# A change to a kernel

A Trainium2 kernel in raw Bass. Each change is traced through the code before it is run; then its result is given, and at the end why.

## The inputs

From the reference program:

~~~python
D_MODEL = 1024
BATCH = 1
SEQ = 512
DEPTH = 1
DEC_BATCH = 8
DEC_SEQ = 1
PAST_LEN = 4096
PAGE_SIZE = 128
PLE_DIM = 256
N_HEADS = 16
QK_NOPE = 64
QK_ROPE = 32
V_HEAD = 64
Q_LORA = 384
KV_LORA = 256
ROPE_THETA = 10000.0
ATTN_SCALE = (QK_NOPE + QK_ROPE) ** -0.5
Q_BLOCK = 128
C_CONV = 512
CONV_WIDTH = 31
CONV_STATE = CONV_WIDTH - 1
N_GROUPS = 4
EXPERTS_PER_GROUP = 8
N_EXPERTS = N_GROUPS * EXPERTS_PER_GROUP
TOP_K = 2
D_EXPERT = 256
MOE_BLOCK = 128
DN_ALPHA = (2 * DEPTH) ** 0.25
DN_BETA = (8 * DEPTH) ** -0.25
LN_EPS = 1e-5
RMS_EPS = 1e-6
NEG_INF = -1e30
OFF_KV = Q_LORA
OFF_KR = OFF_KV + KV_LORA
OFF_CONV = OFF_KR + QK_ROPE
OFF_GA = OFF_CONV + 2 * C_CONV
OFF_GB = OFF_GA + D_MODEL
D_IN = OFF_GB + D_MODEL
IN_OFFSETS = (OFF_KV, OFF_KR, OFF_CONV, OFF_GA, OFF_GB)
kernel_name = "hybrid_conv_mla_hiermoe_deepnorm_step"
~~~

The reference program's inputs, by name, type and shape:

~~~text
x_prompt: float32 [1, 512, 1024]
x_sample: float32 [8, 1, 1024]
cache_ckv: float32 [1, 320, 128, 256]
cache_krope: float32 [1, 320, 128, 32]
state_conv: float32 [1, 8, 30, 512]
page_table: int32 [8, 32]
p_prompt: float32 [1, 1, 512, 256]
p_sample: float32 [1, 8, 1, 256]
w_in: float32 [1, 1024, 3744]
q_norm_g: float32 [1, 384]
w_uq: float32 [1, 384, 1536]
kv_norm_g: float32 [1, 256]
w_uk: float32 [1, 256, 16, 64]
w_uv: float32 [1, 256, 16, 64]
w_o_attn: float32 [1, 1024, 1024]
w_dw: float32 [1, 31, 512]
b_dw: float32 [1, 512]
conv_ln_g: float32 [1, 512]
conv_ln_b: float32 [1, 512]
w_pw2: float32 [1, 512, 1024]
w_out: float32 [1, 1024, 1024]
ln1_g: float32 [1, 1024]
ln1_b: float32 [1, 1024]
w_group: float32 [1, 1024, 4]
w_router: float32 [1, 1024, 32]
w_gate: float32 [1, 32, 1024, 256]
w_up: float32 [1, 32, 1024, 256]
w_down: float32 [1, 32, 256, 1024]
ln2_g: float32 [1, 1024]
ln2_b: float32 [1, 1024]
w_ple_gate: float32 [1, 1024, 1024]
w_ple_proj: float32 [1, 256, 1024]
ple_norm_g: float32 [1, 1024]
~~~

## The kernel

This version passes the check below. Parts that the changes do not touch are left out, as marked.

~~~python
from contextlib import ExitStack
import numpy as np
import concourse.bass as bass
from concourse import mybir
F32 = mybir.dt.float32
I32 = mybir.dt.int32
U32 = mybir.dt.uint32
ALU = mybir.AluOpType
ACT = mybir.ActivationFunctionType
AX = mybir.AxisListType
P = 128
D = 1024
NPR = 512
NS = 8
T = NPR + NS
TH = T // 2
# ... lines 17 to 22 stand in the diff
KC = CC // P
CW = 31
NA = KKV + 1 + KQ + 2 * KC
B_CKV, B_KR, B_CQ, B_CA, B_CB = 0, KKV, KKV + 1, KKV + 1 + KQ, KKV + 1 + KQ + KC
PAIRW = 2 * KQ * P + 2 * KKV * P + 2 * KVL
PAGE, NPAGES = 128, 32
NPOOL = 5 * NS * NPAGES // 4
NEXP, NGRP, EPG, DE = 32, 4, 8, 256
CAP = 64
EPAIRS = NEXP // 2
OVB = 2 * T // CAP
SLOTS = (NEXP + OVB) * CAP
# ... lines 35 to 41 stand in the diff
H_X2, H_PLE, H_STEPS, HA_STEPS = 10, 11, 14, 6
SCALE = float((NOPE + ROPE) ** -0.5)
ALPHA = float(2.0 ** 0.25)
LN_EPS, RMS_EPS = 1e-5, 1e-6
# ... lines 46 to 63 left out
A_HT = 12480
# ... lines 65 to 71 left out
A_KT = A_QT + 4 * T
# ... lines 73 to 75 left out
A_KRING = A_PT + 2 * 2048
# ... lines 77 to 81 left out
A_ERING = A_PAIR
# ... lines 83 to 85 left out
A_PC = A_WUV + 2048
A_PTS = A_PC + 512
# ... lines 88 to 98 left out
A_XG = A_MIX
# ... lines 100 to 109 left out
A_F = A_W0
ARENA = max(A_END1, A_W0 + 2 * EW)
def decoder_layer(nc, a, o):
    ctx = ExitStack()
    with ctx:
        def sb(name, shape, dt=F32):
            return ctx.enter_context(nc.sbuf_tensor(name, shape, dt))
        def sem(name):
            return ctx.enter_context(nc.semaphore(name))
        arena = sb("arena", [P, ARENA])
        ps = ctx.enter_context(nc.psum_tensor("ps", [P, 8, 512], F32))
# ... lines 121 to 124 left out
        pages = sb("pages", [1, NS * NPAGES], I32)
        eps = sb("eps", [P, 2])
        ident, ones, utri, maskw = con[:, CI:CI + P], con[:, C1:C1 + P], con[:, CU:CU + P], con[:, CM:CM + 512]
        xT = at(A_XT, KD * T).rearrange("p (k t) -> p k t", k=KD)
        hT = at(A_HT, NA * T).rearrange("p (b t) -> p b t", b=NA)
# ... lines 130 to 140 left out
        def take(n):
            small[0] += n
            return at(small[0] - n, n)
# ... lines 144 to 151 left out
        kT = at(A_KT, 4 * NPR).rearrange("p (s x t) -> p s x t", s=2, x=2)
        vv = at(A_V, 2 * NPR).rearrange("p (s j v) -> p s j v", s=2, j=4)
        vf = at(A_V, 2 * NPR).rearrange("p (s n) -> p s n", s=2)
# ... lines 155 to 157 left out
        mx = sb("mx", [P, 2, 4])
        nb = sb("nb", [P, 2, 4])
        rs = sb("rs", [P, 2, 4])
        rr = sb("rr", [P, 2, 4])
        def sqc(c):
            return at(A_S + c * T, T)
        kring = at(A_KRING, 2 * 3072).rearrange("p (s n) -> p s n", s=2)
# ... lines 165 to 174 stand in the diff
        pc = at(A_PC, 512).rearrange("p (s n) -> p s n", s=2)
        pts = at(A_PTS, 512).rearrange("p (s n) -> p s n", s=2)
        olat = at(A_OLAT, 256)
        olT = at(A_OLT, 512).rearrange("p (c r n) -> p c r n", c=KKV, r=2)
        ckvs = take(KVL)[0:NS]
        pnT = take(P)[0:NS]
        assert small[0] <= A_END1
        sm = sb("sm", [P, 8])
        rsum = sb("rsum", [P, 20])
        pnm = sb("pnm", [P, NS])
        er = at(A_ERING, 2 * 20 * P).rearrange("p (s k m) -> p s k m", s=2, k=20)
# ... lines 186 to 208 left out
        ms, ms2, ohs, pos, ef, gx, gg = (by_tile(n) for n in (32, 32, 32, 32, 2, 4, 4))
# ... lines 210 to 216 left out
        slotu = sb("slotu", [P, 2, TILES], U32)
# ... lines 218 to 220 left out
        tokrow = at(A_X1T + 512, P)[0:SLOTS // P]
        idx = sb("idx", [P, SLOTS // P], U32)
        idc = sb("idc", [P, 2], U32)
        wx = [at(A_W0, 2 * EW).rearrange("p (x n) -> p x n", x=2), at(A_W1, 2 * EW).rearrange("p (x n) -> p x n", x=2)]
        xg = at(A_XG, 2 * D).rearrange("p (s n) -> p s n", s=2)
# ... lines 226 to 232 left out
        fb = at(A_F, 10 * D).rearrange("p (s n) -> p s n", s=10)
        fbT = at(A_F + 9 * D, D).rearrange("p (k n) -> p k n", k=KD)
        zrow = at(A_MIX, P)[0:SLOTS // P]
        x1d = nc.dram_tensor("x1_scratch", (T, D), F32, kind="Internal").ap()
        ybd = nc.dram_tensor("y_scratch", (SLOTS, D), F32, kind="Internal").ap()
        tokd = nc.dram_tensor("token_of_slot", (SLOTS, 1), F32, kind="Internal").ap()
        s_con = sem("s_con")
# ... lines 240 to 254 left out
        s_kf = sem("s_kf")
# ... lines 256 to 267 left out
        s_ta = sem("s_ta")
        s_td = sem("s_td")
        s_o = sem("s_o")
        s_ot = sem("s_ot")
# ... lines 272 to 277 stand in the diff
        s_sqc = sem("s_sqc")
        s_d = sem("s_d")
        s_da = sem("s_da")
        s_dd = sem("s_dd")
        s_sk = sem("s_sk")
        s_ske = sem("s_ske")
        s_rnd = sem("s_rnd")
        s_pcx = sem("s_pcx")
        s_pt = sem("s_pt")
        s_pte = sem("s_pte")
        s_ov = sem("s_ov")
# ... lines 289 to 308 left out
        s_tl = sem("s_tl")
# ... lines 310 to 318 left out
        s_own = sem("s_own")
        class Moe:
            def __init__(self, n):
                self.ic = sem(n + "ic")
                self.xg = [sem(n + "xga"), sem(n + "xgb")]
# ... lines 324 to 331 left out
                self.y = sem(n + "y")
                self.ya = sem(n + "ya")
                self.yd = sem(n + "yd")
                self.yw = [sem(n + "ywa"), sem(n + "ywb")]
# ... lines 336 to 341 stand in the diff
            sp.dma_start(con[:], a["con"]).then_inc(s_con, 16)
            sp.dma_start(xT[:, 0:4], a["xT"][:, 0:4]).then_inc(s_x, 16)
            sp.dma_start(w1[:, 0], a["w1"][0]).then_inc(s_w1[0], 16)
            sp.dma_start(xT[:, 4:8], a["xT"][:, 4:8]).then_inc(s_x, 16)
            sp.dma_start(w1[:, 1], a["w1"][1]).then_inc(s_w1[1], 16)
            sp.dma_start(rq, a["rope"][0]).then_inc(s_con, 16)
            sp.dma_start(rc, a["rope"][1]).then_inc(s_con, 16)
            sp.dma_start(rsn, a["rope"][2]).then_inc(s_con, 16)
            sp.dma_start(vec[:], a["vec"]).then_inc(s_con, 16)
            sp.dma_start(pages[:], a["pages"]).then_inc(s_con, 16)
            sp.dma_start(exs[:], a["state"]).then_inc(s_con, 16)
# ... lines 353 to 360 left out
            sp.dma_start(tokd.rearrange("(q p) o -> q (p o)", p=P), zrow[:]).then_inc(s_z, 16)
            with sp.Fori(1, PAIRS // 2) as i:
                for s in range(2):
                    sp.wait_ge(s_g, 4 * (2 * i + s - 1))
                    sp.dma_start(pw[:, s], a["wpair"][bass.ds(2 * i + s, 1)].rearrange("a p n -> (a p) n")
                                 ).then_inc(s_pw[s], 16)
            sp.wait_ge(s_nrm, N_NRM)
            sp.dma_start(o["ckv"], hT[:, B_CKV:B_CKV + KKV, :]).then_inc(s_out, 16)
            sp.dma_start(o["krope"], hT[64:96, B_KR, :]).then_inc(s_out, 16)
# ... lines 370 to 394 stand in the diff
            sp.wait_ge(s_z, 16)
            sp.dma_start(wuv[:], a["wuv"]).then_inc(s_wuv, 16)
# ... lines 397 to 406 stand in the diff
                    sp.sem_inc(s_own, 1)
                    v_pages(r, g, g)
# ... lines 409 to 414 stand in the diff
            for s in range(2):
                sp.dma_start(wo[:, s], a["wo"][s]).then_inc(s_wo[s], 16)
            sp.wait_ge(s_out, 64)
            sp.dma_start(wbig[:], a["w_out"]).then_inc(s_wb, 16)
            sp.dma_start(rw[:], a["w_rt"]).then_inc(s_wb, 16)
            with sp.Fori(1, KD // 2) as i:
                for s in range(2):
                    sp.wait_ge(s_b, 2 * i + s - 1)
                    sp.dma_start(wo[:, s], a["wo"][bass.ds(2 * i + s, 1)].rearrange("a p k m -> (a p) k m")
                                 ).then_inc(s_wo[s], 16)
            sp.wait_ge(s_mt, KD)
            sp.dma_start(x1[:, 0:4], a["x"][0:NPR].rearrange("(t p) n -> p t n", p=P)).then_inc(s_wb, 16)
            sp.dma_start(x1[0:NS, 4], a["x"][NPR:T]).then_inc(s_wb, 16)
            sp.dma_start(lnr[:], a["lnrows"][:, 0:2]).then_inc(s_wb, 16)
# ... lines 429 to 432 left out
            for t in range(TILES):
                sp.wait_ge(s_fd, FD * (t + 1))
                sp.dma_start(x1d[t * P:t * P + ROWS[t]], x1[0:ROWS[t], t]).then_inc(s_x1, 16)
# ... lines 436 to 438 left out
            sp.dma_start(ln2r[:], a["lnrows"][:, 2:4]).then_inc(s_plw, 16)
            sp.wait_ge(s_r, R_STEPS)
            sp.dma_start(pgr[:], a["lnrows"][:, 4]).then_inc(s_plw, 16)
# ... lines 442 to 450 left out
            with sp.If(flag > 0):
                with sp.Fori(0, OVB // 2) as i:
                    sp.wait_ge(s_ovr, i + 1)
                    sp.sem_inc(s_own, 1)
# ... lines 455 to 460 left out
            for t in range(TILES):
                sp.wait_ge(s_hd, H_STEPS * (t + 1))
                sp.dma_start(o["y"][t * P:t * P + ROWS[t]], fb[0:ROWS[t], 6 + t % 2]).then_inc(s_yo[t % 2], 16)
# ... lines 464 to 467 left out
        def _(pe):
            mm = nc.tensor.matmul
            tr = nc.tensor.transpose
# ... lines 471 to 485 left out
            pe.wait_ge(s_con, 112)
# ... lines 487 to 498 left out
            def gen_q(p, s, x, n):
                if x == 0:
                    pe.wait_ge(s_pw[s], 16 * n)
                    if isinstance(p, int) and p == 0:
                        pe.wait_ge(s_nrm, N_NRM)
# ... lines 504 to 534 left out
            def scores(p, s, x):
                hh = 2 * p + x
                if x == 0:
                    pe.wait_ge(s_gd, 6 * p + 5)
                    pe.wait_ge(s_ga, 4 * p + 4)
                    if isinstance(p, int) and p == 0:
                        pe.wait_ge(s_kf, 4)
# ... lines 542 to 567 left out
            def values(p, s):
# ... lines 569 to 574 left out
                y.then_inc(s_o, 1)
# ... lines 576 to 599 left out
            pe.wait_ge(s_gd, 6 * PAIRS)
# ... lines 601 to 617 left out
            pe.wait_ge(s_ln, LN_STEPS)
            pe.wait_ge(s_sqc, 2 * KC + 1)
            def unit(r, jj, u):
                s, slot = jj % 2, u % 2
                if u == 0:
                    pe.wait_ge(s_er[s], 32 * r + 16 * (jj // 2 + 1))
                    pe.wait_ge(s_da, 1 + 8 * r + 2 * jj)
                elif u == 1:
# ... lines 626 to 628 left out
                w0, n = ((0, KD), (KD, KC), (KD + KC, KD))[u]
                for k in range(n):
                    for h in range(2):
                        mov = aT[:, k] if u == 1 else xT[:, k]
                        y = mm(ps[:, 2 * slot + h, 0:TH], er[:, s, w0 + k], mov[:, h * TH:(h + 1) * TH],
                               start=(k == 0), stop=(k == n - 1))
                y.then_inc(s_d, 1)
# ... lines 636 to 664 stand in the diff
                pe.wait_ge(s_on, 1 + r)
                pe.sem_inc(s_own, 1)
                for bb in range(4):
# ... lines 668 to 682 stand in the diff
                        y = mm(ps[32 * bb:32 * bb + 32, 7, 0:KVL], pts[:, s, u * P + 32 * bb:u * P + 32 * bb + 32],
                               kk[:, bb, u], start=False, stop=(g == 15 and u == 1))
                y.then_inc(s_ov, 1)
            def o_turn(r):
                pe.wait_ge(s_on, 1 + r + 1)
                for c in range(KKV):
                    y = tr(ps[:, 6, c * P:(c + 1) * P], olat[:, c * P:(c + 1) * P], ident)
                y.then_inc(s_pt, 1)
            def round_(r):
                for half in range(2):
                    for q in range(6):
                        unit(r, 2 * half + q // 3, q % 3)
                        lo, hi = (16 * q) // 6, (16 * (q + 1)) // 6
                        for g in range(lo, hi):
                            if half == 0:
                                k_step(r, g)
# ... lines 699 to 704 stand in the diff
                o_turn(r)
            pe.sem_inc(s_d, 4)
            pe.sem_inc(s_ov, 2)
            with pe.Fori(0, 2) as r:
                round_(r)
            pe.wait_ge(s_wuv, 16)
            pe.wait_ge(s_pte, 1 + 36)
            for hd in range(HEADS):
                x = hd % 2
                for c in range(KKV):
                    y = mm(ps[64 * x:64 * x + 64, 4, (hd // 2) * NS:(hd // 2 + 1) * NS],
# ... lines 716 to 720 left out
            pe.wait_ge(s_ot, PAIRS)
# ... lines 722 to 738 left out
            def turn_x1(t):
                n = ROWS[t]
                pe.wait_ge(s_fd, FD * (t + 1))
# ... lines 742 to 753 left out
            pe.wait_ge(s_mt, KD)
            for t in range(TILES):
                n, s = ROWS[t], t % 2
                if t >= 2:
                    pe.wait_ge(s_fd, FD * (t - 2) + 1)
# ... lines 759 to 770 left out
            mm(ps[:, 7, 256:288], ones, pf[:, TILES], start=True, stop=True).then_inc(s_rp, 1)
            pe.wait_ge(s_tl, 16)
            tr(ps[:, 6, 0:SLOTS // P], tokrow[:, :], ident[0:SLOTS // P, 0:SLOTS // P]).then_inc(s_rp, 1)
            def experts(m, p, n, w, xslot, wwait, credit=0):
                pe.wait_ge(m.xg[xslot], 16 * n)
# ... lines 776 to 845 left out
        def _(act):
# ... lines 847 to 856 left out
            av(tmp[64:128, 0], hT[0:64, B_KR], ACT.Copy).then_inc(s_kro, 1)
            act.wait_ge(s_ini, N_INI)
            act.wait_ge(s_ss, 1)
            av(tmph[:, 1], ps[:, 4:6, 0:TH], ACT.Sqrt, bias=eps[:, 0:1], scale=1.0 / KVL).then_inc(s_rt, 1)
            act.wait_ge(s_ss, 2)
            av(tmph[:, 2], ps[:, 6:8, 0:TH], ACT.Sqrt, bias=eps[:, 0:1], scale=1.0 / QL).then_inc(s_rt, 1)
            for c in range(KC):
                av(hT[:, B_CB + c], hT[:, B_CB + c], ACT.Sigmoid).then_inc(s_u, 1)
# ... lines 865 to 867 left out
            def out_k(p, s):
                act.wait_ge(s_g, 4 * p + 2)
                for x in range(2):
                    av(kT[0:64, s, x], ps[64 * x:64 * x + 64, 0, :], ACT.Copy).then_inc(s_ga, 1)
# ... lines 872 to 879 left out
            def out_p(p, x):
                hh = 2 * p + x
                if not (isinstance(p, int) and p == 0):
                    act.wait_ge(s_o, p)
# ... lines 884 to 887 left out
            def pair(p, s, last=False):
# ... lines 889 to 898 left out
                act.wait_ge(s_o, p + 1)
# ... lines 900 to 910 left out
            pair(PAIRS - 2, 0)
            pair(PAIRS - 1, 1, last=True)
# ... lines 913 to 917 left out
            for c in range(KC):
                act.wait_ge(s_ln, 7 + c)
                av(aT[:, c], aT[:, c], ACT.Silu, bias=vec[:, VLB + c:VLB + c + 1],
# ... lines 921 to 926 stand in the diff
                    act.wait_ge(s_dd, 1 + 4 * r + jj)
                    av(sgh, ps[:, 0:2, 0:TH], ACT.Sigmoid).then_inc(s_da, 1)
# ... lines 929 to 946 stand in the diff
                                    act.wait_ge(s_pt, 18 * r + g)
                                av(pc[:, g % 2], S[:, g * 256:(g + 1) * 256], ACT.Exp, bias=sm[:, 1:2], scale=SCALE,
                                   accum_out=rsum[:, g:g + 1]).then_inc(s_pcx, 1)
                    if half == 0:
                        act.wait_ge(s_sk, 17 * r + 17)
                        av(S[:, 4096:4097], ps[:, 4, 0:1], ACT.Copy).then_inc(s_ske, 1)
            act.wait_ge(s_os, 1)
            av(oT[:, :, NPR:T], ps[:, 4, 0:PAIRS * NS].rearrange("p (k b) -> p k b", k=PAIRS), ACT.Copy).then_inc(s_ose, 1)
# ... lines 955 to 962 left out
            for t in range(TILES):
                act.wait_ge(s_fd, FD * t + 4)
# ... lines 965 to 969 left out
            av(gg[:], gx[:], ACT.Exp).then_inc(s_ra, 1)
            act.wait_ge(s_r, R_EXP2)
            av(gf, gf, ACT.Exp).then_inc(s_ra, 1)
            def experts(m, p, xs, n, c=0):
# ... lines 974 to 978 left out
                if not (isinstance(n, int) and n == 0):
                    act.wait_ge(m.yw[xs], 16 * n)
                av(yb[:, xs, 0:512], ps[:, 6, :], ACT.Copy).then_inc(m.ya, 1)
# ... lines 982 to 984 left out
                rows = ybd[q * P:(q + 1) * P] if isinstance(q, int) else ybd[bass.ds(q * P, P)]
                act.dma_start(rows, yb[:, xs]).then_inc(m.yw[xs], 16)
# ... lines 987 to 993 left out
            with act.If(flag > 0):
                act.wait_ge(moe.yw[0], 16 * EPAIRS // 2)
                act.sem_inc(ovm.xa, 1)
                act.sem_inc(ovm.ya, 1)
                act.sem_inc(s_ovr, 1)
                with act.Fori(0, OVB // 2) as i:
                    experts(ovm, i, 0, 0, c=1)
                    act.wait_ge(ovm.yw[0], 16 * i + 16)
                    act.sem_inc(s_ovr, 1)
            with act.Else():
                act.wait_ge(moe.y, EPAIRS)
            for t in range(TILES):
# ... lines 1006 to 1013 left out
                av(fb[0:n, 5], ps[0:n, 0:2, :].rearrange("p h n -> p (h n)"), ACT.Sigmoid).then_inc(s_hsc, 1)
                act.wait_ge(s_hd, H_STEPS * t + H_PLE)
                av(fb[0:n, 8], fb[0:n, 5], ACT.Square, accum_out=rstd[0:n, 0:1]).then_inc(s_hsc, 1)
                act.wait_ge(s_hsc, HA_STEPS * t + 5)
                av(rstd[0:n, 1:2], rstd[0:n, 0:1], ACT.Sqrt, bias=eps[0:n, 0:1], scale=1.0 / D).then_inc(s_hsc, 1)
        @block.vector
        def _(dve):
# ... lines 1021 to 1025 left out
            v.memset(qlat, 0.0).then_inc(s_ini, 1)
            v.memset(qrs, 0.0).then_inc(s_ini, 1)
            dve.wait_ge(s_ht, KKV)
            h = hT[:, B_CKV:B_CKV + KKV]
            v.tensor_tensor(sq[:, 0:KKV], h, h, ALU.mult).then_inc(s_sq, 1)
            dve.wait_ge(s_ht, B_CQ + KQ)
            h = hT[:, B_CQ:B_CQ + KQ]
            v.tensor_tensor(sq[:, KKV:KKV + KQ], h, h, ALU.mult).then_inc(s_sq, 1)
            dve.wait_ge(s_con, 112)
            dve.wait_ge(s_kro, 1)
            kr = hT[64:128, B_KR]
            v.tensor_tensor(tmp[64:128, 0], tmp[64:128, 0], rsn[64:128], ALU.mult).then_inc(s_nrm, 1)
            v.tensor_tensor(kr, kr, rc[64:128], ALU.mult).then_inc(s_nrm, 1)
            dve.wait_ge(s_nrm, 2)
            v.tensor_tensor(kr, kr, tmp[64:128, 0], ALU.add).then_inc(s_nrm, 1)
# ... lines 1041 to 1061 left out
            def conv_s():
                e3 = exw.rearrange("p (b w) -> p b w", b=NS)
                for c in range(KC):
# ... lines 1065 to 1068 left out
                    v.tensor_reduce(aT[:, c, NPR:T], e3, AX.X, ALU.add).then_inc(s_sc, 1)
# ... lines 1070 to 1072 left out
            def out_q(p, s, x):
# ... lines 1074 to 1079 left out
                v.tensor_copy(dst, qT[64:128, s, x, NPR:T]).then_inc(s_gd, 1)
# ... lines 1081 to 1083 left out
            def out_lat(p):
                dve.wait_ge(s_g, 4 * p + 4)
                for x in range(2):
                    sl = slice(2 * p + x, 2 * p + x + 1) if isinstance(p, int) else bass.ds(2 * p + x, 1)
# ... lines 1088 to 1090 left out
            def masks(p, x):
# ... lines 1092 to 1094 left out
                for n, i in enumerate((0, 2, 1, 3)):
                    dve.wait_ge(s_s, 3 * hh + (1, 1, 2, 3)[n])
                    dve.sem_inc(s_own, 1)
# ... lines 1098 to 1109 left out
            def out_p(p, x):
                hh = 2 * p + x
                if not (isinstance(p, int) and p == 0):
                    dve.wait_ge(s_o, p)
# ... lines 1114 to 1167 left out
            v.tensor_copy(qrs[:, :, 0:HEADS], ps[0:32, 0, 0:P].rearrange("p (b h) -> p b h", b=NS)).then_inc(s_qc, 1)
            v.tensor_copy(ckvs, ps[0:NS, 1, 0:KVL]).then_inc(s_qc, 1)
            v.tensor_copy(krs[:], hT[64:96, B_KR, NPR:T]).then_inc(s_qc, 1)
# ... lines 1171 to 1180 left out
            dve.sem_inc(s_dd, 1)
            dve.sem_inc(s_on, 1)
            dve.sem_inc(s_pte, 1)
            dve.wait_ge(s_qc, 3)
            def gated(r, jj):
                dve.wait_ge(s_d, 4 + 12 * r + 3 * jj + 2)
                dve.wait_ge(s_da, 1 + 8 * r + 2 * jj + 1)
# ... lines 1188 to 1202 stand in the diff
                dve.wait_ge(s_pt, 18 * r + 1)
                v.tensor_copy(pnT, ps[0:NS, 6, 0:P]).then_inc(s_pte, 1)
                for g in range(16):
# ... lines 1206 to 1218 stand in the diff
                v.tensor_copy(olT[:, :, bass.ds(r, 1)].rearrange("p c a n -> p c (a n)"),
                              ps[:, 6, 0:256].rearrange("p (c n) -> p c n", c=KKV)).then_inc(s_pte, 1)
            def b_block(j, s):
                dve.wait_ge(s_b, j + 1)
                sl = slice(j, j + 1) if isinstance(j, int) else bass.ds(j, 1)
                if not (isinstance(j, int) and j == 0):
                    dve.wait_ge(s_mt, j)
                v.tensor_tensor(sgh, ps[:, 2 * s:2 * s + 2, 0:TH],
                                sigBh[:, sl].rearrange("p a h t -> p (a h) t"), ALU.mult).then_inc(s_bt, 1)
                dve.wait_ge(s_bt, j + 1)
                m = mixT[:, sl].rearrange("p a t -> p (a t)")
# ... lines 1230 to 1260 left out
            for t in range(TILES):
# ... lines 1262 to 1267 left out
                dve.wait_ge(s_fd, FD * t + 1)
# ... lines 1269 to 1345 left out
            def experts(m, p, xs, n, c=0):
# ... lines 1347 to 1353 left out
                if not (isinstance(n, int) and n == 0):
                    dve.wait_ge(m.yw[xs], 16 * n)
                v.tensor_copy(yb[:, xs, 512:1024], ps[:, 7, :]).then_inc(m.yd, 1)
# ... lines 1357 to 1362 left out
            with dve.If(flag > 0):
                dve.wait_ge(moe.yw[0], 16 * EPAIRS // 2)
                dve.sem_inc(ovm.xd, 1)
                dve.sem_inc(ovm.yd, 1)
# ... lines 1367 to 1371 left out
            for t in range(TILES):
                n, b = ROWS[t], H_STEPS * t
                dve.wait_ge(s_gt[t % 2][0], 16 * (t // 2 + 1))
                v.tensor_scalar(fb[0:n, t % 2], fb[0:n, t % 2], gates[0:n, 0, t:t + 1], None, ALU.mult).then_inc(s_hd, 1)
                dve.wait_ge(s_hd, b + 1)
                dve.wait_ge(s_gt[t % 2][1], 16 * (t // 2 + 1))
                v.scalar_tensor_tensor(out=fb[0:n, 8], in0=fb[0:n, 2 + t % 2], scalar=gates[0:n, 1, t:t + 1],
                                       in1=fb[0:n, t % 2], op0=ALU.mult, op1=ALU.add).then_inc(s_hd, 1)
# ... lines 1380 to 1386 left out
                v.tensor_tensor(fb[0:n, 5], fb[0:n, 5], ps[0:n, 2:4, :].rearrange("p h n -> p (h n)"),
# ... lines 1388 to 1393 left out
                y = fb[0:n, 6 + t % 2]
                v.scalar_tensor_tensor(out=y, in0=fb[0:n, 5], scalar=rstd[0:n, 1:2], in1=pgr[0:n], op0=ALU.mult,
                                       op1=ALU.mult).then_inc(s_hd, 1)
                dve.wait_ge(s_hd, b + 13)
# ... lines 1398 to 1424 stand in the diff
                q = p if c == 0 else EPAIRS + p
# ... lines 1426 to 1435 stand in the diff
            with pool.Fori(1, EPAIRS // 2) as i:
                for s in range(2):
                    gather(moe, 2 * i + s, s)
            pool.wait_ge(moe.xt, EPAIRS)
            flag = pool.value_load(ovi[0:1, 16:17], min_val=0, max_val=OVB)
            with pool.If(flag > 0):
                pool.sem_inc(ovm.xt, 1)
                with pool.Fori(0, OVB // 2) as i:
# ... lines 1444 to 1447 left out
            pool.wait_ge(moe.yw[0], 16 * EPAIRS // 2)
            pool.wait_ge(moe.yw[1], 16 * EPAIRS // 2)
            for t in range(TILES):
                n = ROWS[t]
# ... lines 1452 to 1458 stand in the diff
    con = np.zeros((P, NCON), np.float32)
    q = np.arange(P)
    con[:, CI:CI + P] = np.eye(P)
    con[:, C1:C1 + P] = 1.0
    con[:, CU:CU + P] = q[:, None] < q[None, :]
    con[:, CM + 384:CM + 512] = np.where(q[None, :] <= q[:, None], 0.0, NEG)
    con[:, CTHR:CTHR + 8] = CAP * np.arange(1, 9)
    con[:, CGID:CGID + 32] = np.arange(32) // EPG
    con[:, CEID:CEID + 32] = np.arange(32)
    con[:, CEB:CEB + 32] = CAP * np.arange(32)
# ... lines 1469 to 1476 left out
    half = ROPE // 2
# ... lines 1478 to 1489 left out
def laid_out(i):
# ... lines 1491 to 1494 left out
    kr = w_in[:, o_kr:o_kr + ROPE]
    krs = np.concatenate([kr[:, 16:], kr[:, :16]], 1)
# ... lines 1497 to 1506 left out
    ukt = np.zeros((PAIRS, P, 2, KVL), np.float32)
    ukt[:, :NOPE] = uk.transpose(2, 1, 0).reshape(NOPE, PAIRS, 2, KVL).transpose(1, 0, 2, 3)
    wpair = np.concatenate([uq, by_pair(uk), by_pair(uv), ukt.reshape(PAIRS, P, -1)], -1)
    gates = np.concatenate([blocks(w_in[:, o_ga:o_ga + D]), blocks(i["w_pw2"][0]), blocks(w_in[:, o_ga + D:])], 2)
    vec = np.concatenate([np.asarray(v).reshape(-1, P).T for v in
                          (i["q_norm_g"][0], i["kv_norm_g"][0], i["b_dw"][0], i["conv_ln_g"][0], i["conv_ln_b"][0])]
                         + [i["w_dw"][0].T.reshape(KC, P, CW).transpose(1, 0, 2).reshape(P, KC * CW)], 1)
    state = np.zeros((P, KC, NS, CW), np.float32)
    state[..., :CW - 1] = i["state_conv"][0].transpose(2, 0, 1).reshape(KC, P, NS, CW - 1).transpose(1, 0, 2, 3)
    ex = np.concatenate([i["w_gate"][0], i["w_up"][0]], -1).reshape(NEXP, KD, P, 2 * DE).transpose(0, 2, 1, 3)
    dn = i["w_down"][0].reshape(NEXP, 2, P, D).transpose(0, 2, 1, 3)
# ... lines 1518 to 1534 stand in the diff
def kernel(**inputs):
    import concourse.bacc as bacc
    from concourse.bass_utils import run_bass_kernel_spmd
    arrays = laid_out({n: np.asarray(v) for n, v in inputs.items()})
# ... lines 1539 to 1544 left out
    y, ckv, kr, cp, cs = (r[f"out_{n}"] for n in ("y", "ckv", "krope", "conv_p", "conv_s"))
    ckv = ckv.transpose(2, 1, 0).reshape(T, KVL)
    kr = kr.T
# ... lines 1548 to 1552 left out
~~~

## The check

Each version is built for the chip and then run in the instruction-level simulator with its race detector on. The run must end, and the outputs must be finite and agree with the reference within bounds. A version can fail by a data race, a semaphore race, a deadlock, NaN or inf, wrong values, a read of memory that it has not written, or a refusal by the build. The simulator fills memory that was never written with NaN and refuses most reads of bytes that still belong to an earlier tile.

## Change 1, to the kernel above

~~~diff
--- before.py
+++ after.py
@@ -17,6 +17,7 @@
 KD = D // P
 QL, KVL, ROPE, NOPE, VH = 384, 256, 32, 64, 64
 KQ, KKV = QL // P, KVL // P
+KR = (KVL + ROPE) // 3
 HEADS = 16
 PAIRS = HEADS // 2
 CC = 512
@@ -35,7 +36,7 @@
 EW = KD * 2 * DE + 2 * D
 TILES = 5
 ROWS = [P, P, P, P, NS]
-N_NRM, LN_STEPS, RND, FD = 10, 10, 9, 8
+N_NRM, LN_STEPS, RND, FD = 10, 10, 13, 8
 CONV_STEPS = KC * CW
 N_INI = 6
 R_EXP, R_EXP2, R_RANK, R_SLOT, R_STEPS = 12, 19, 29, 51, 57
@@ -165,10 +166,8 @@
         qlat = take(KKV * NS * 32).rearrange("p (c b h) -> p c b h", c=KKV, b=NS)
         qrr = take(NS * HEADS).rearrange("p (b h) -> p b h", b=NS)
         qrs = take(NS * 32).rearrange("p (b h) -> p b h", b=NS)[0:32]
-        qcur = take(KKV * 4 * 32).rearrange("p (c b h) -> p c b h", c=KKV, b=4)
-        qrcur = take(4 * 32).rearrange("p (b h) -> p b h", b=4)[0:32]
-        knew = sb("knew", [P, KKV, 4])
-        krnew = sb("krnew", [32, 4])
+        qcur = take(3 * 4 * 32).rearrange("p (c b h) -> p c b h", c=3, b=4)[0:KR]
+        knew = sb("knew", [KR, 3, 4])
         krs = sb("krs", [32, NS])
         S = at(A_S, 4104)
         wuv = at(A_WUV, 2048).rearrange("p (c n) -> p c n", c=KKV)
@@ -272,6 +271,7 @@
         s_qs = sem("s_qs")
         s_qc = sem("s_qc")
         s_k = [sem("s_ka"), sem("s_kb")]
+        s_kp = [sem("s_kpa"), sem("s_kpb")]
         s_wuv = sem("s_wuv")
         s_er = [sem("s_era"), sem("s_erb")]
         s_cm = sem("s_cm")
@@ -336,6 +336,10 @@
         moe, ovm = Moe("m_"), Moe("o_")
         s_ovw = sem("s_ovw")
         s_ovr = sem("s_ovr")
+        def kpage(s, j):
+            return kring[0:KR, s, j * 3 * P:(j + 1) * 3 * P]
+        def vpage(s, j):
+            return kring[:, s, j * KVL:(j + 1) * KVL]
         block = ctx.enter_context(nc.Block())
         @block.sync
         def _(sp):
@@ -370,25 +374,17 @@
             sp.wait_ge(s_gl, 2 * KC)
             sp.dma_start(o["conv_p"], ext[:, :, NPR:NPR + CW - 1]).then_inc(s_out, 16)
             sp.dma_start(o["conv_s"], exs[:]).then_inc(s_out, 16)
-            def page(r, bb, n):
-                return sp.value_load(pages[0:1, bass.ds(4 * NPAGES * r + bb * NPAGES + n, 1)], min_val=0, max_val=NPOOL - 1)
+            numbers = [sp.alloc_register(f"sp_page{j}") for j in range(4)]
             def k_pages(r, g, s):
-                kk = kring[:, s, 0:2048].rearrange("p (b u n) -> p b u n", b=4, u=2)
-                kr = kring[0:32, s, 2048:3072].rearrange("p (b u n) -> p b u n", b=4, u=2)
-                for bb in range(4):
-                    for u in range(2):
-                        pg = page(r, bb, 2 * g + u)
-                        sp.dma_start(kk[:, bb, u, :], a["kcT"][bass.ds(pg, 1)].rearrange("a p n -> (a p) n")
-                                     ).then_inc(s_k[s], 16)
-                        sp.dma_start(kr[:, bb, u, :], a["krT"][bass.ds(pg, 1)].rearrange("a p n -> (a p) n")
-                                     ).then_inc(s_k[s], 16)
+                sp.load(numbers, pages[0:1, bass.ds(8 * (16 * r + g), 4)])
+                for j in range(4):
+                    pg = sp.snap(numbers[j], min_val=0, max_val=NPOOL - 1)
+                    sp.dma_start(kpage(s, j), a["kT"][bass.ds(pg, 1)].rearrange("a p n -> (a p) n")).then_inc(s_k[s], 16)
             def v_pages(r, g, s):
-                kk = kring[:, s, 0:2048].rearrange("p (b u n) -> p b u n", b=4, u=2)
-                for bb in range(4):
-                    for u in range(2):
-                        pg = page(r, bb, 2 * g + u)
-                        sp.dma_start(kk[:, bb, u, :], a["vc"][bass.ds(pg, 1)].rearrange("a p n -> (a p) n")
-                                     ).then_inc(s_k[s], 16)
+                sp.load(numbers, pages[0:1, bass.ds(8 * (16 * r + g), 4)])
+                for j in range(4):
+                    pg = sp.snap(numbers[j], min_val=0, max_val=NPOOL - 1)
+                    sp.dma_start(vpage(s, j), a["vc"][bass.ds(pg, 1)].rearrange("a p n -> (a p) n")).then_inc(s_k[s], 16)
             sp.wait_ge(s_con, 112)
             sp.wait_ge(s_ha, NA)
             sp.wait_ge(s_o, PAIRS)
@@ -397,10 +393,12 @@
             with sp.Fori(0, 2) as r:
                 for g in range(2):
                     sp.wait_ge(s_ov, 2 + 17 * r - 1 + g)
+                    sp.sem_inc(s_own, 1)
                     k_pages(r, g, g)
                 with sp.Fori(1, 8) as gg:
                     for s in range(2):
                         sp.wait_ge(s_sk, 17 * r + 2 * gg + s - 1)
+                        sp.sem_inc(s_own, 1)
                         k_pages(r, 2 * gg + s, s)
                 for g in range(2):
                     sp.wait_ge(s_sk, 17 * r + 15 + g)
@@ -409,6 +407,7 @@
                 with sp.Fori(1, 8) as gg:
                     for s in range(2):
                         sp.wait_ge(s_ov, 2 + 17 * r + 2 * gg + s)
+                        sp.sem_inc(s_own, 1)
                         v_pages(r, 2 * gg + s, s)
             sp.wait_ge(s_d, 4 + 24)
             sp.wait_ge(s_os, 1)
@@ -636,29 +635,25 @@
             def k_step(r, g):
                 s = g % 2
                 if g == 0:
-                    pe.wait_ge(s_rnd, RND * r + 4)
+                    pe.wait_ge(s_rnd, RND * r + 8)
                 pe.wait_ge(s_ske, 1 + 17 * r + max(g - 1, 0))
-                pe.wait_ge(s_k[s], 3072 * r + 256 * (g // 2 + 1))
-                kk = kring[:, s, 0:2048].rearrange("p (b u c n) -> p b u c n", b=4, u=2, c=2)
-                kr = kring[0:32, s, 2048:3072].rearrange("p (b n) -> p b n", b=4)
-                for c in range(KKV):
+                pe.wait_ge(s_k[s], 1024 * r + 64 * (g // 2 + 1))
+                pe.wait_ge(s_kp[s], 1024 * r + 64 * (g // 2 + 1))
+                kk = kring[0:KR, s].rearrange("p (b u c n) -> p b u c n", b=4, u=2, c=3)
+                for c in range(3):
                     for bb in range(4):
-                        mm(ps[32 * bb:32 * bb + 32, 4 + s, 0:256], qcur[:, c, bb], kk[:, bb, :, c, :],
-                           start=(c == 0), stop=False)
-                for bb in range(4):
-                    y = mm(ps[32 * bb:32 * bb + 32, 4 + s, 0:256], qrcur[:, bb], kr[:, bb],
-                           start=False, stop=True)
+                        y = mm(ps[32 * bb:32 * bb + 32, 4 + s, 0:256], qcur[:, c, bb], kk[:, bb, :, c, :],
+                               start=(c == 0), stop=(c == 2))
                 y.then_inc(s_sk, 1)
             def k_new(r):
                 pe.wait_ge(s_ske, 1 + 17 * r + 15)
                 for bb in range(4):
-                    for c in range(KKV):
-                        mm(ps[32 * bb:32 * bb + 32, 4, 0:1], qcur[:, c, bb], knew[:, c, bb:bb + 1],
-                           start=(c == 0), stop=False)
-                    y = mm(ps[32 * bb:32 * bb + 32, 4, 0:1], qrcur[:, bb], krnew[:, bb:bb + 1], start=False, stop=True)
+                    for c in range(3):
+                        y = mm(ps[32 * bb:32 * bb + 32, 4, 0:1], qcur[:, c, bb], knew[:, c, bb:bb + 1],
+                               start=(c == 0), stop=(c == 2))
                 y.then_inc(s_sk, 1)
             def v_new(r):
-                pe.wait_ge(s_rnd, RND * r + 7)
+                pe.wait_ge(s_rnd, RND * r + 11)
                 pe.wait_ge(s_pte, 1 + 18 * r)
                 tr(ps[0:NS, 6, 0:P], pnm[:, :], ident).then_inc(s_pt, 1)
                 pe.wait_ge(s_pte, 1 + 18 * r + 1)
@@ -668,15 +663,23 @@
                     y = mm(ps[32 * bb:32 * bb + 32, 7, 0:KVL], pnT[:, 32 * bb:32 * bb + 32], ckvs[:, :],
                            start=True, stop=False)
                 y.then_inc(s_ov, 1)
+            def v_turn(r, g):
+                s = g % 2
+                pe.wait_ge(s_pcx, 17 * r + g + 2)
+                if g == 0:
+                    pe.wait_ge(s_ske, 1 + 17 * r + 17)
+                elif g >= 2:
+                    pe.wait_ge(s_pte, 1 + 18 * r + g)
+                for u in range(2):
+                    y = tr(ps[:, 4 + s, u * P:(u + 1) * P], pc[:, s, u * P:(u + 1) * P], ident)
+                y.then_inc(s_pt, 1)
             def v_step(r, g):
                 s = g % 2
-                pe.wait_ge(s_pcx, 17 * r + g + 2)
-                pe.wait_ge(s_pte, 1 + 18 * r + g + 1)
-                for u in range(2):
-                    y = tr(ps[:, 6, u * P:(u + 1) * P], pc[:, s, u * P:(u + 1) * P], ident)
-                y.then_inc(s_pt, 1)
+                if g < 15:
+                    v_turn(r, g + 1)
                 pe.wait_ge(s_pte, 1 + 18 * r + g + 2)
-                pe.wait_ge(s_k[s], 3072 * r + 2048 + 128 * (g // 2 + 1))
+                pe.wait_ge(s_k[s], 1024 * r + 512 + 64 * (g // 2 + 1))
+                pe.wait_ge(s_kp[s], 1024 * r + 512 + 64 * (g // 2 + 1))
                 kk = kring[:, s, 0:2048].rearrange("p (b u n) -> p b u n", b=4, u=2)
                 for u in range(2):
                     for bb in range(4):
@@ -699,6 +702,7 @@
                             else:
                                 if g == 0:
                                     v_new(r)
+                                    v_turn(r, 0)
                                 v_step(r, g)
                     if half == 0:
                         k_new(r)
@@ -921,6 +925,9 @@
                    scale=vec[:, VLG + c:VLG + c + 1]).then_inc(s_sqc, 1)
             act.sem_inc(s_da, 1)
             act.sem_inc(s_ske, 1)
+            act.wait_ge(s_o, PAIRS)
+            for s in range(2):
+                act.dma_start(er[:, s], a["wgate"][s]).then_inc(s_er[s], 16)
             def gate(r, jj, u):
                 act.wait_ge(s_d, 4 + 12 * r + 3 * jj + u + 1)
                 if u == 0:
@@ -929,18 +936,28 @@
                 else:
                     av(sigBh[:, bass.ds(4 * r + jj, 1)].rearrange("p a h t -> p (a h) t"), ps[:, 0:2, 0:TH],
                        ACT.Sigmoid).then_inc(s_da, 1)
+            def next_block(s, j):
+                act.dma_start(er[:, s], a["wgate"][j].rearrange("a p k m -> (a p) k m")
+                              ).then_inc(s_er[s], 16)
             with act.Fori(0, 2) as r:
                 for half in range(2):
                     for q in range(6):
                         if q % 3 != 1:
                             gate(r, 2 * half + q // 3, q % 3)
+                        if q % 3 == 2:
+                            s = q // 3
+                            if half == 0:
+                                next_block(s, bass.ds(4 * r + 2 + s, 1))
+                            else:
+                                with act.If(r < 1):
+                                    next_block(s, slice(4 + s, 5 + s))
                         for g in range((16 * q) // 6, (16 * (q + 1)) // 6):
                             if half == 0:
                                 act.wait_ge(s_sk, 17 * r + g + 1)
                                 av(S[:, g * 256:(g + 1) * 256], ps[:, 4 + g % 2, 0:256], ACT.Copy).then_inc(s_ske, 1)
                             else:
                                 if g == 0:
-                                    act.wait_ge(s_rnd, RND * r + 6)
+                                    act.wait_ge(s_rnd, RND * r + 10)
                                     av(rsum[:, 16:17], S[:, 4096:4097], ACT.Exp, bias=sm[:, 1:2],
                                        scale=SCALE).then_inc(s_pcx, 1)
                                 if g >= 2:
@@ -1188,15 +1205,20 @@
                 v.tensor_tensor(mixh[:, bass.ds(4 * r + jj, 1)].rearrange("p a h t -> p (a h) t"),
                                 ps[:, 2:4, 0:TH], sgh, ALU.mult).then_inc(s_dd, 1)
             with dve.Fori(0, 2) as r:
-                v.tensor_copy(qcur, qlat[:, :, bass.ds(4 * r, 4), :]).then_inc(s_rnd, 1)
-                v.tensor_copy(qrcur, qrs[:, bass.ds(4 * r, 4), :]).then_inc(s_rnd, 1)
-                v.tensor_copy(knew[:], hT[:, B_CKV:B_CKV + KKV, bass.ds(NPR + 4 * r, 4)]).then_inc(s_rnd, 1)
-                v.tensor_copy(krnew[:], krs[:, bass.ds(4 * r, 4)]).then_inc(s_rnd, 1)
+                now, new = bass.ds(4 * r, 4), bass.ds(NPR + 4 * r, 4)
+                ckv = hT[:, B_CKV:B_CKV + KKV]
+                v.tensor_copy(qcur[:, 0:2], qlat[0:KR, :, now, :]).then_inc(s_rnd, 1)
+                v.tensor_copy(qcur[0:32, 2], qrs[:, now, :]).then_inc(s_rnd, 1)
+                v.tensor_copy(knew[:, 0:2], ckv[0:KR, :, new]).then_inc(s_rnd, 1)
+                v.tensor_copy(knew[0:32, 2], krs[:, now]).then_inc(s_rnd, 1)
+                for c in range(KKV):
+                    v.tensor_copy(qcur[32 + 32 * c:64 + 32 * c, 2], qlat[KR:P, c, now, :]).then_inc(s_rnd, 1)
+                    v.tensor_copy(knew[32 + 32 * c:64 + 32 * c, 2], ckv[KR:P, c, new]).then_inc(s_rnd, 1)
                 gated(r, 0)
                 gated(r, 1)
                 dve.wait_ge(s_ske, 1 + 17 * r + 17)
                 v.tensor_reduce(sm[:, 0:1], S[:, 0:4097], AX.X, ALU.max).then_inc(s_rnd, 1)
-                dve.wait_ge(s_rnd, RND * r + 5)
+                dve.wait_ge(s_rnd, RND * r + 9)
                 v.tensor_scalar(sm[:, 1:2], sm[:, 0:1], -SCALE, None, ALU.mult).then_inc(s_rnd, 1)
                 dve.wait_ge(s_pcx, 17 * r + 1)
                 v.tensor_scalar(pnm[:], con[:, bass.ds(CM8 + NS * r, NS)], rsum[:, 16:17], None, ALU.mult).then_inc(s_rnd, 1)
@@ -1206,13 +1228,13 @@
                     if g in (2, 10):
                         gated(r, 2 + (g == 10))
                     dve.wait_ge(s_pt, 18 * r + g + 2)
-                    dve.wait_ge(s_ov, 2 + 17 * r + max(g - 1, 0))
-                    v.tensor_copy(pts[:, g % 2], ps[:, 6, 0:256]).then_inc(s_pte, 1)
+                    dve.wait_ge(s_ov, 2 + 17 * r + (g if g >= 2 else 0))
+                    v.tensor_copy(pts[:, g % 2], ps[:, 4 + g % 2, 0:256]).then_inc(s_pte, 1)
                 dve.wait_ge(s_pcx, 17 * r + 17)
                 v.tensor_reduce(sm[:, 3:4], rsum[:, 0:17], AX.X, ALU.add).then_inc(s_rnd, 1)
-                dve.wait_ge(s_rnd, RND * r + 8)
+                dve.wait_ge(s_rnd, RND * r + 12)
                 v.reciprocal(sm[:, 4:5], sm[:, 3:4]).then_inc(s_rnd, 1)
-                dve.wait_ge(s_rnd, RND * r + 9)
+                dve.wait_ge(s_rnd, RND * r + 13)
                 dve.wait_ge(s_ov, 2 + 17 * r + 17)
                 v.tensor_scalar(olat, ps[:, 7, 0:KVL], sm[:, 4:5], None, ALU.mult).then_inc(s_on, 1)
                 dve.wait_ge(s_pt, 18 * r + 18)
@@ -1398,27 +1420,55 @@
                 v.tensor_tensor(y, y, x, ALU.add).then_inc(s_hd, 1)
         @block.gpsimd
         def _(pool):
-            g = nc.gpsimd
+            gp = nc.gpsimd
             pool.wait_ge(s_nrm, 3)
             for s in range(2):
                 for x in range(2):
-                    g.tensor_copy(kT[64:128, s, x], hT[64:128, B_KR, 0:NPR]).then_inc(s_kf, 1)
+                    gp.tensor_copy(kT[64:128, s, x], hT[64:128, B_KR, 0:NPR]).then_inc(s_kf, 1)
+            numbers = [pool.alloc_register(f"pool_page{j}") for j in range(4)]
+            def k_pages(r, g, s):
+                pool.load(numbers, pages[0:1, bass.ds(8 * (16 * r + g) + 4, 4)])
+                for j in range(4):
+                    pg = pool.snap(numbers[j], min_val=0, max_val=NPOOL - 1)
+                    pool.dma_start(kpage(s, 4 + j), a["kT"][bass.ds(pg, 1)].rearrange("a p n -> (a p) n")
+                                   ).then_inc(s_kp[s], 16)
+            def v_pages(r, g, s):
+                pool.load(numbers, pages[0:1, bass.ds(8 * (16 * r + g) + 4, 4)])
+                for j in range(4):
+                    pg = pool.snap(numbers[j], min_val=0, max_val=NPOOL - 1)
+                    pool.dma_start(vpage(s, 4 + j), a["vc"][bass.ds(pg, 1)].rearrange("a p n -> (a p) n")
+                                   ).then_inc(s_kp[s], 16)
+            pool.wait_ge(s_con, 112)
             pool.wait_ge(s_o, PAIRS)
-            with pool.Fori(0, KD // 2) as i:
-                for s in range(2):
-                    pool.wait_ge(s_d, 4 + 3 * (2 * i + s) - 3)
-                    g.dma_start(er[:, s], a["wgate"][bass.ds(2 * i + s, 1)].rearrange("a p k m -> (a p) k m")
-                                ).then_inc(s_er[s], 16)
+            with pool.Fori(0, 2) as r:
+                for g in range(2):
+                    pool.wait_ge(s_ov, 2 + 17 * r - 1 + g)
+                    pool.sem_inc(s_own, 1)
+                    k_pages(r, g, g)
+                with pool.Fori(1, 8) as gg:
+                    for s in range(2):
+                        pool.wait_ge(s_sk, 17 * r + 2 * gg + s - 1)
+                        pool.sem_inc(s_own, 1)
+                        k_pages(r, 2 * gg + s, s)
+                for g in range(2):
+                    pool.wait_ge(s_sk, 17 * r + 15 + g)
+                    pool.sem_inc(s_own, 1)
+                    v_pages(r, g, g)
+                with pool.Fori(1, 8) as gg:
+                    for s in range(2):
+                        pool.wait_ge(s_ov, 2 + 17 * r + 2 * gg + s)
+                        pool.sem_inc(s_own, 1)
+                        v_pages(r, 2 * gg + s, s)
             pool.wait_ge(s_z, 16)
             pool.wait_ge(s_r, R_SLOT)
             for t in range(TILES):
                 n = ROWS[t]
                 for k in range(2):
-                    g.indirect_dma_start(tokd, bass.IndirectOffsetOnAxis(ap=slotu[0:n, k, t:t + 1], axis=0),
+                    gp.indirect_dma_start(tokd, bass.IndirectOffsetOnAxis(ap=slotu[0:n, k, t:t + 1], axis=0),
                                          con[0:n, CTOK + t:CTOK + t + 1], None).then_inc(s_tk, 16)
             pool.wait_ge(s_tk, 32 * TILES)
             pool.wait_ge(s_r, R_SLOT + 2)
-            g.dma_start(tokrow, tokd.rearrange("(q p) o -> q (p o)", p=P)).then_inc(s_tl, 16)
+            gp.dma_start(tokrow, tokd.rearrange("(q p) o -> q (p o)", p=P)).then_inc(s_tl, 16)
             pool.wait_ge(s_r, R_STEPS)
             pool.wait_ge(s_x1, 16 * TILES)
             def gather(m, p, xs, c=0):
@@ -1426,10 +1476,10 @@
                 sl = slice(q, q + 1) if isinstance(q, int) else bass.ds(q, 1)
                 if c or not (isinstance(p, int) and p < 2):
                     pool.wait_ge(m.xt, p - 1 if c == 0 else p + 1)
-                g.tensor_copy(idc[:, xs:xs + 1], idx[:, sl]).then_inc(m.ic, 1)
+                gp.tensor_copy(idc[:, xs:xs + 1], idx[:, sl]).then_inc(m.ic, 1)
                 pool.wait_ge(m.ic, p + 1)
                 pool.sem_inc(s_own, 1)
-                g.indirect_dma_start(xg[:, xs], None, x1d, bass.IndirectOffsetOnAxis(ap=idc[:, xs:xs + 1], axis=0)
+                gp.indirect_dma_start(xg[:, xs], None, x1d, bass.IndirectOffsetOnAxis(ap=idc[:, xs:xs + 1], axis=0)
                                      ).then_inc(m.xg[xs], 16)
             for s in range(2):
                 gather(moe, s, s)
@@ -1452,7 +1502,7 @@
                 if t >= 2:
                     pool.wait_ge(s_hd, H_STEPS * (t - 2) + 2)
                 for k in range(2):
-                    g.indirect_dma_start(fb[0:n, 2 * k + t % 2], None, ybd,
+                    gp.indirect_dma_start(fb[0:n, 2 * k + t % 2], None, ybd,
                                          bass.IndirectOffsetOnAxis(ap=slotu[0:n, k, t:t + 1], axis=0)
                                          ).then_inc(s_gt[t % 2][k], 16)
 def constants():
@@ -1518,17 +1568,18 @@
     con, rope = constants()
     rows = np.stack([i[n][0] for n in ("ln1_g", "ln1_b", "ln2_g", "ln2_b", "ple_norm_g")])
     ple = np.concatenate([i["p_prompt"][0].reshape(NPR, -1), i["p_sample"][0].reshape(NS, -1)])
-    ckv = i["cache_ckv"][0]
+    ckv, ckr = i["cache_ckv"][0], i["cache_krope"][0]
+    kT = np.concatenate([ckv[..., :KR], ckv[..., P:P + KR], ckr, ckv[..., KR:P], ckv[..., P + KR:]], 2).transpose(0, 2, 1)
+    steps = i["page_table"].reshape(2, 4, NPAGES // 2, 2).transpose(0, 2, 1, 3)
     out = {
         "xT": chunks(x.T), "x": x, "w1": blocks(first), "wpair": wpair, "wgate": gates, "wo": blocks(i["w_o_attn"][0]),
         "wuv": chunks(uv.reshape(KVL, -1)), "w_out": chunks(i["w_out"][0]),
         "w_rt": chunks(np.concatenate([i["w_group"][0], i["w_router"][0]], 1)),
         "wexp": np.concatenate([ex.reshape(NEXP, P, -1), dn.reshape(NEXP, P, -1)], -1),
         "w_plg": chunks(i["w_ple_gate"][0]), "w_plp": chunks(i["w_ple_proj"][0]), "plT": chunks(ple.T),
-        "kcT": ckv.transpose(0, 2, 1).reshape(NPOOL, KKV, P, PAGE).transpose(0, 2, 1, 3).reshape(NPOOL, P, -1),
-        "krT": i["cache_krope"][0].transpose(0, 2, 1), "vc": ckv,
+        "kT": kT.reshape(NPOOL, 3, KR, PAGE).transpose(0, 2, 1, 3).reshape(NPOOL, KR, 3 * PAGE), "vc": ckv,
         "state": state, "vec": vec, "con": con, "rope": rope,
-        "lnrows": np.broadcast_to(rows[None], (P, 5, D)), "pages": i["page_table"].reshape(1, -1),
+        "lnrows": np.broadcast_to(rows[None], (P, 5, D)), "pages": steps.reshape(1, -1),
     }
     return {n: np.ascontiguousarray(v) for n, v in out.items()}
 OUTS = {"y": (T, D), "ckv": (P, KKV, T), "krope": (ROPE, T), "conv_p": (P, KC, CW - 1), "conv_s": (P, KC, NS, CW)}
~~~

### Trace

1. The diff in order.
 - `KR = (256+32)//3 = 96`; `RND` 9 to 13.
 - `qcur` becomes [96,3,4,32] and `knew` [96,3,4]; `qrcur` and `krnew` go.
 - New `s_kp` pair, `kpage`, `vpage`.
 - SP: four page registers, pages j=0..3 on `s_k`; Pool takes pages 4..7 on `s_kp`.
 - PE: `k_step` and `k_new` run three contractions of 96 rows; the new `v_turn` transposes into banks 4/5 instead of 6, one step ahead.
 - ACT: takes the `er` loads from Pool; wait on `s_rnd` moves to 10.
 - DVE: eight gather copies, new `s_rnd`, `s_ov` waits, `pts` read from banks 4/5.
 - Pool: `g` becomes `gp`; host side: a `kT` array and reordered `pages`.

2. K layout. The host rows are ckv 0:96, ckv 128:224, then kr(32), ckv 96:128, ckv 224:256. On chip `qcur[:,0:2]` takes rows 0:96 of both chunks. `qcur[0:32,2]` takes `qrs`, and `qcur[32+32c:64+32c,2]` takes `qlat[96:128,c]`. Contraction rows match, and `knew` is built the same way. Every one of the 96x3 rows is written before PE reads, as eight increments precede `pe.wait_ge(s_rnd, RND*r+8)`. The partition moves start at 96 and land at 32 and 64, 32 partitions each, with a single input per copy. Closed.

3. Ring layout. Page j occupies columns 384j..384j+383, and 8*384 = 3072 fills a slot. The view `(b u c n)` reads j=2b+u. The host transposes pages to (r, g, b, u), so the offset 8*(16r+g)+j is right, and Pool adds 4. V pages are 256 wide, 2048 in all, and match the `(b u n)` view.

4. Page semaphores. Each step adds 4*16 = 64 on `s_k[s]` and 64 on `s_kp[s]`. Eight K steps and eight V steps per slot give 1024 per round. K waits 1024r+64(g//2+1) and V adds 512, which matches. Can two steps be in flight on one semaphore? The load for g=2 waits `s_sk` ≥ 17r+1, which is k_step 0 finished, and that step waited for its full count. For V, g=2 waits `s_ov` ≥ 2+17r+2, which is v_step 0 done. At r=1 the g=0 K load waits 18, which is v_step 14. No mix. Pool reads `pages` after `s_con` 112, that is 7 DMAs of 16.

5. Does Pool write `kring` too early, lacking SP's `s_ha` wait? Its first load needs `s_ov` ≥ 1, raised by `pe.sem_inc(s_ov, 2)` after PE has passed `s_ln` and `s_sqc`. What else lies at `A_KRING` is in left-out lines, so only that order can be stated.

6. `er` on ACT. The initial loads give 16 per slot. At half 0, q=2 and 5, the load of block 4r+2+s follows `gate(..., 2)`, which waits for that slot's third unit. At half 1, r=0, blocks 4+s are loaded. Counts run 16, 32, 48, 64 against PE's 32r+16(jj//2+1): 16, 32, 48, 64. The first two loads lose the old `s_d` wait, but ACT sits behind its Silu waits on `s_ln` up to 10 and behind `s_o` = 8. Closed as far as printed.

7. `s_rnd`. Copies 1..8, max 9, negate 10, `pnm` 11, sum 12, reciprocal 13. The waits 8, 9, 10, 11, 12, 13 agree.

8. Banks 4/5. `v_turn(0)` waits `s_ske` ≥ 1+17r+17, ACT's copy of the new-token score, so bank 4 is free, and step 15's copy of bank 5 is counted too. `v_turn(g)` for g≥2 waits `s_pte` ≥ 1+18r+g. Copy g-2 raises it to 1+18r+1+(g-1) = 1+18r+g. Good. The DVE copy g waits `s_pt` 18r+g+2, which is turn g, and `s_ov` 2+17r+g, which is v_step g-2, the last reader of that `pts` slot. The Trainium skill (PSUM) asks for a semaphore guard by bank and quadrant between engines, and these waits supply it.

9. Does the one-step lookahead agree with the interleave of gate units? `v_step(r,g)` now begins with `v_turn(r, g+1)`, whose wait is `pe.wait_ge(s_pcx, 17r + (g+1) + 2)`. `s_pcx` gains 1 from the new-token Exp and 1 per Exp g, so exp g brings 17r+g+2. Thus v_step g needs exp g+1.
 Groups per q in half 1, from (16q)//6: q=0: 0,1; q=1: 2,3,4; q=2: 5,6,7; q=3: 8,9; q=4: 10,11,12; q=5: 13,14,15.

10. Run r=0, half 1, q=0. PE issues `unit(0,2,0)`, v_new, v_turn 0, v_step 0 (turn 1), v_step 1 (turn 2, needs `s_pcx` ≥ 4). ACT runs `gate(0,2,0)`, the new-token Exp, exp 0, exp 1: `s_pcx` = 3. At q=1, `q % 3 != 1` is false, so ACT has no gate and proceeds to exp 2. It waits `s_pt` ≥ 2 (turn 0) and brings `s_pcx` to 4. PE passes.

11. q=1. PE issues `unit(0,2,1)`, then v_steps 2, 3, 4. ACT's exps 3 and 4 need turns 1 and 2, both issued; `s_pcx` reaches 1+5 = 6. v_step 4 calls `v_turn(0,5)`, which waits `s_pcx` ≥ 7, that is exp 5.
 ACT's exp 5 belongs to q=2. Before it comes `gate(0,2,2)`, with `act.wait_ge(s_d, 4 + 0 + 6 + 2 + 1)` = 13. `s_d` is 4 from `sem_inc`, plus 6 units of half 0, plus units (2,0) and (2,1): 12. The thirteenth is `unit(0,2,2)`, which PE issues at q=2, behind v_step 4.

12. Can anything break that ring? Within PE's program, `unit` of q=2 follows the whole g loop of q=1. Within ACT's, the gate is written before the g loop. No other printed line raises `s_d` in the loop, and `s_pcx` rises only with ACT's Exps. DVE's `gated(r,2)` at g=2 needs `s_d` ≥ 12 and ACT's first gate, both present, so it is no rescuer. PE holds at `s_pcx` 7 and ACT at `s_d` 13 for ever. In the old code v_step 4 waited only for exp 4, so PE went on to the unit.

13. Remaining places. `k_step` has no lookahead and its `s_ske` waits trail, so half 0 of round 0 completes. SP and Pool then wait on `s_ov`, as consequences only.

14. Weighing. Layout, counts and bank guards agree where printed. The left-out arena map leaves small room for an earlier overlap fault. The circular wait between PE's `v_turn(0,5)` and ACT's `gate(0,2,2)` follows from program order alone and holds on every schedule. The forecast is a deadlock in the first round's value half.

Verdict before the run: it deadlocks (chance of passing: 3 in 100).

### Result

The version deadlocked.

~~~text
DeadlockException: Deadlock detected!
simulate(): machine quiescent with 5 timeline(s) still parked — deadlock:
  Core 0: ACT waits for PE, PE waits for ACT.
  The program has branches, so an instruction said to be still to come may never run.
  Core 0: ACT is stuck at I-6766 (FusedRegOps, just before kernel.py:937): s_d (Sem146) is 12 and must be >= 13. PE I-1441 (Matmult, kernel.py:632) adds 1 on each pass of its loop, and PE is stuck in that loop at I-1965; 11 more instructions would add to it.
  Core 0: PE is stuck at I-1965 (EventSemaphore, just before kernel.py:674): s_pcx (Sem152) is 6 and must be >= 7. ACT I-3628 (Activation, kernel.py:961) adds 1 on each pass of its loop, and ACT is stuck in that loop at I-6766; 16 more instructions would add to it.
  Core 0: SP is stuck at I-390 (EventSemaphore, just before kernel.py:384): s_ov (Sem155) is 7 and must be >= 8. PE I-1875 (Matmult, kernel.py:663) adds 1 on each pass of its loop, and PE is stuck in that loop at I-1965; 16 more instructions would add to it.
  Core 0: PL is stuck at I-6387 (EventSemaphore, just before kernel.py:1436): s_ov (Sem155) is 7 and must be >= 8. PE I-1875 (Matmult, kernel.py:663) adds 1 on each pass of its loop, and PE is stuck in that loop at I-1965; 16 more instructions would add to it.
  Core 0: DVE is stuck at I-5495 (RegisterAlu, just before kernel.py:1232): s_pt (Sem153) is 6 and must be >= 7. PE I-1864 (Matmult, kernel.py:658) adds 1 on each pass of its loop, and PE is stuck in that loop at I-1965; 17 more instructions would add to it.
~~~

## Trying a fix

Step 11 found this ring. PE I-1965 is `v_turn(0, 5)`, with s_pcx 6 short of 7; ACT I-6766 is `gate(0, 2, 2)`, with s_d 12 short of 13. SP, PL and DVE wait on PE. ACT must run each Exp one step ahead of its gates.

~~~diff
--- before.py
+++ after.py
@@ -952,5 +952,7 @@
                                 with act.If(r < 1):
                                     next_block(s, slice(4 + s, 5 + s))
-                        for g in range((16 * q) // 6, (16 * (q + 1)) // 6):
+                        lo = (16 * q) // 6 + (half if q > 0 else 0)
+                        hi = min(16, (16 * (q + 1)) // 6 + half)
+                        for g in range(lo, hi):
                             if half == 0:
                                 act.wait_ge(s_sk, 17 * r + g + 1)
~~~

In half 1 ACT now runs Exps 0-2, 3-5, 6-8, 9-10, 11-13 and 14-15, so each group covers the last `v_turn` of PE's group before the next gate. Exp g needs only turn g-2, which PE issues after a unit ACT does not delay. Counts and order on `s_pcx` stay as they were, and half 0 is unchanged. The remaining risk is a later fault that the stop hid, in round 1 or in overlaps at left-out addresses. Chance of passing: 90 in 100.

The patched version passed the check.

The run confirms the patch in the simulator, and it was not run on a chip. It cures the fault. What it gives up is that ACT's gates in slices q = 2, 3 and 5 of half 1 each stand behind one more Exp than before; the gate of q = 0 does not, and q = 1 and 4 have none. "ACT must run each Exp one step ahead" is too strong: PE could move each slice's last `v_turn` behind the next unit. "A unit ACT does not delay" is false: `unit(0, 3, 0)` waits `s_da` 7, raised by ACT's gates.

## Why change 1 failed

The rule is that an engine cannot pass its own unmet wait, so a wait in one stream must not need work that the other stream places behind a wait for work that the first issues only after its own wait. It follows from the code. Before the change `v_step` waited for the Exp of its own group, which ACT runs in the same slice. The Trainium skill (Debugging Trainium Hangs) lists unsatisfiable semaphore waits as a cause of hangs, and ScalarE is strict FIFO, so a chip would hang too (not run).

The trace in hindsight. The forecast was right. Steps 9 to 11 decided it by running the one-group lookahead against the group table. Step 12 rightly ruled out DVE as a rescuer, and step 13 named SP and Pool as consequences. Step 5 (what else lies at `A_KRING`), part of step 6 (the `er` region) and the overlap doubt in step 14 rest on left-out arena lines. The failing run does not settle them; the pass of the patched version does so only for the simulator. That version keeps the K layout, page semaphores and bank guards of steps 2 to 8 as they are.

To carry over. When one engine's loop gains a one-step lookahead inside a hand-made interleave with other work, write out both engines' group tables and check, at each slice boundary, that the step looked for is not behind a wait on work that the first engine issues later.
